# A change to a kernel

A Trainium2 kernel in Tile. Each change is traced through the code before it is run; then its result is given, and at the end why.

## The inputs

From the reference program:

~~~python
D_MODEL = 1024
BATCH = 1
SEQ = 512
DEPTH = 1
DEC_BATCH = 1
DEC_SEQ = 32
PAST_LEN = 128
CHUNK = 64
PLE_DIM = 256
M_HEADS = 4
M_INNER = 2 * D_MODEL
M_HD = M_INNER // M_HEADS
CONV_W = 4
H_EXPAND = 128
H_WIDTH = D_MODEL
H_HEADS = H_WIDTH // H_EXPAND
IN_SIZES = (M_INNER, M_INNER, M_INNER, M_HEADS, M_HEADS, H_WIDTH, H_WIDTH, H_WIDTH, H_WIDTH, D_MODEL, D_MODEL)
N_IN = 3 * M_INNER + 2 * M_HEADS + 4 * H_WIDTH + 2 * D_MODEL
EPS = 1e-6
kernel_name = 'mlstm_hgrn2_gated_stream_step'
_drawn_inputs = setup_inputs
def setup_inputs(seed: int = 0) -> dict:
    key = jax.random.key(seed)
    ks = jax.random.split(key, 32)
    nrm = lambda k, s, sc: jax.random.normal(k, s, jnp.float32) * sc
    return {
        'x_prompt': nrm(ks[0], (BATCH, SEQ, D_MODEL), 1.0),
        'x_sample': nrm(ks[1], (DEC_BATCH, DEC_SEQ, D_MODEL), 1.0),
        'state_conv': nrm(ks[2], (DEPTH, DEC_BATCH, CONV_W - 1, M_INNER), 1.0),
        'state_mlstm_C': nrm(ks[3], (DEPTH, DEC_BATCH, M_HEADS, M_HD, M_HD), 0.05),
        'state_mlstm_n': nrm(ks[4], (DEPTH, DEC_BATCH, M_HEADS, M_HD), 0.05),
        'state_mlstm_m': nrm(ks[5], (DEPTH, DEC_BATCH, M_HEADS), 1.0),
        'state_hgrn': nrm(ks[6], (DEPTH, DEC_BATCH, H_HEADS, H_EXPAND, H_EXPAND), 0.1),
        'p_prompt': nrm(ks[7], (DEPTH, BATCH, SEQ, PLE_DIM), 1.0),
        'p_sample': nrm(ks[8], (DEPTH, DEC_BATCH, DEC_SEQ, PLE_DIM), 1.0),
        'norm_g': 1.0 + nrm(ks[9], (DEPTH, D_MODEL), 0.1),
        'w_in': nrm(ks[10], (DEPTH, D_MODEL, N_IN), D_MODEL ** -0.5),
        'b_ig': nrm(ks[11], (DEPTH, M_HEADS), 0.1),
        'b_fg': jnp.linspace(3.0, 6.0, M_HEADS)[None, :] + nrm(ks[12], (DEPTH, M_HEADS), 0.1),
        'conv_w': nrm(ks[13], (DEPTH, CONV_W, M_INNER), CONV_W ** -0.5),
        'conv_b': nrm(ks[14], (DEPTH, M_INNER), 0.02),
        'w_qm': nrm(ks[15], (DEPTH, M_HEADS, M_HD, M_HD), M_HD ** -0.5),
        'w_km': nrm(ks[16], (DEPTH, M_HEADS, M_HD, M_HD), M_HD ** -0.5),
        'mnorm_g': 1.0 + nrm(ks[17], (DEPTH, M_INNER), 0.1),
        'm_skip': 1.0 + nrm(ks[18], (DEPTH, M_INNER), 0.1),
        'w_brm': nrm(ks[19], (DEPTH, M_INNER, D_MODEL), M_INNER ** -0.5),
        'hgrn_lb': nrm(ks[20], (DEPTH + 1, H_WIDTH), 0.1),
        'hnorm_g': 1.0 + nrm(ks[21], (DEPTH, H_WIDTH), 0.1),
        'w_brh': nrm(ks[22], (DEPTH, H_WIDTH, D_MODEL), H_WIDTH ** -0.5),
        'w_out': nrm(ks[23], (DEPTH, D_MODEL, D_MODEL), D_MODEL ** -0.5),
        'w_ple': nrm(ks[24], (DEPTH, PLE_DIM, D_MODEL), PLE_DIM ** -0.5),
        'w_pg': nrm(ks[25], (DEPTH, D_MODEL, D_MODEL), D_MODEL ** -0.5),
        'final_g': 1.0 + nrm(ks[26], (D_MODEL,), 0.1),
    }
def setup_inputs(seed=0):
    import zlib
    import numpy as np
    out = dict(_drawn_inputs(seed))
    spreads = {}
    factors = {'state_hgrn': 8.0, 'm_skip': 3.442}
    for name, (base, spread) in spreads.items():
        noise = np.random.default_rng([zlib.crc32(name.encode()), seed]).standard_normal(out[name].shape)
        drawn = base * np.exp(spread * noise) if base else spread * noise
        out[name] = __import__('jax').numpy.asarray(drawn.astype(out[name].dtype))
    for name, factor in factors.items():
        out[name] = (out[name] * factor).astype(out[name].dtype)
    return out
~~~

## The kernel

This version passes the check below. Parts that the changes do not touch are left out, as marked.

~~~python
from contextlib import ExitStack, nullcontext
import numpy as np
import concourse.bass as bass
import concourse.tile as tile
from concourse import mybir
from concourse._compat import with_exitstack
F32 = mybir.dt.float32
F32R = mybir.dt.float32r
I32 = mybir.dt.int32
U8 = mybir.dt.uint8
AF = mybir.ActivationFunctionType
ALU = mybir.AluOpType
AX = mybir.AxisListType
P = 128
D = 1024
KD = D // P
# ... lines 17 to 20 left out
MH = 4
HD = 512
# ... lines 23 to 25 left out
VW = HD + 4
# ... lines 27 to 31 left out
GAP = 20
# ... lines 33 to 37 left out
WP = 512
# ... lines 39 to 43 left out
GW = 64
# ... lines 45 to 49 left out
EARLY = 16
# ... lines 51 to 59 left out
def hybrid_step(ctx: ExitStack, tc: tile.TileContext, a, o):
    nc = tc.nc
    V, S, G, PE = nc.vector, nc.scalar, nc.gpsimd, nc.tensor
    cp = ctx.enter_context(tc.tile_pool(name="cp", bufs=1))
    wp = ctx.enter_context(tc.tile_pool(name="wp", bufs=NPIECE))
    xp = ctx.enter_context(tc.tile_pool(name="xp", bufs=KD // 2))
    sp = ctx.enter_context(tc.tile_pool(name="sp", bufs=NSLOT))
    tp = ctx.enter_context(tc.tile_pool(name="tp", bufs=2))
    pa = ctx.enter_context(tc.tile_pool(name="pa", bufs=2, space=bass.MemoryType.PSUM))
    dr = ctx.enter_context(tc.tile_pool(name="dr", bufs=1, space=bass.MemoryType.DRAM))
    pd = ctx.enter_context(tc.tile_pool(name="pd", bufs=4, space=bass.MemoryType.PSUM))
    def slot(name, dt=F32):
        return sp.tile([P, SLOT], dt, tag="s", name=name)
    def eslot(name, dt=F32):
        return sp.tile([P, SLOT], dt, tag="e", name=name, bufs=NEVAC)
    def small(name, shape, dt=F32, bufs=2, tag=None):
        return tp.tile(shape, dt, tag=tag or name, name=name, bufs=bufs)
    def two(ap):
        return ap.rearrange("p (a b) -> p a b", a=2)
    def phalves(name):
        return [pd.tile([P, 512], F32, tag="h", name=f"{name}{b}") for b in range(2)]
    def half(b):
        return slice(b * TH, (b + 1) * TH)
    def paux(name):
        return pa.tile([P, 2, 512], F32, tag="a", name=name)
# ... lines 85 to 97 left out
        raw = wp.tile([P, WP], F32, tag="wr", name=name, bufs=NRAW)
# ... lines 99 to 101 left out
    def split_piece(raw, name, cols=WP, chunk=WP, eng=V):
        hi = wp.tile([P, WP], F32R, tag="wh", name=name + "h")
        lo = wp.tile([P, WP], F32R, tag="wl", name=name + "l")
        for c in range(0, cols, chunk):
            c = slice(c, min(c + chunk, cols))
            high = S.copy(hi[:, c], raw[:, c])
            low = eng.tensor_tensor(lo[:, c], raw[:, c], hi[:, c].bitcast(F32), ALU.subtract)
        made[name] = high, low
        return hi, lo
    def weight(src, name, cols=1024, eng=V, chunk=WP):
        raws = [(raw_piece(src[:, c : min(c + WP, cols)], f"{name}r{c}"), min(WP, cols - c)) for c in range(0, cols, WP)]
        return [split_piece(r, f"{name}{i}", n, chunk, eng) for i, (r, n) in enumerate(raws)]
# ... lines 114 to 146 left out
        for _ in range(iters):
# ... lines 148 to 168 left out
    ident = cp.tile([P, P], F32, name="ident")
# ... lines 170 to 235 left out
    uo = cp.tile([P, 16, 2, 3], F32, name="uo")
    ya_d = dr.tile([KD, P, T], F32, name="ya_d")
    ya = []
    st8 = [dict(ub=[], cc=[], cs=[], vt=[], z=[]) for _ in range(MH)]
# ... lines 240 to 254 left out
    def xf_sums(k):
        ring = f"x{int(k in (1, 2))}"
        h = xp.tile([P, 4, TH], F32R, tag=ring, name=f"xfh{k}")
        l = xp.tile([P, 4, TH], F32R, tag=ring, name=f"xfl{k}")
        u = cp.tile([P, T], F32, tag="lm", name=f"xu{k}")
        x11, x12 = u[:, one], u[:, other]
        x21, x22 = (tp.tile([P, TH], F32, tag="half", name=f"xv{k}{b}", bufs=3) for b in range(2))
        (h1, l1), (h2, l2) = ([t.bitcast(F32) for t in xs[i]] for i in (k, k + KD // 2))
        V.tensor_tensor(u, h1, l1, ALU.add)
        for b, t in enumerate((x21, x22)):
            V.tensor_tensor(t, h2[:, half(b)], l2[:, half(b)], ALU.add)
        V.tensor_tensor(x11, x11, x12, ALU.subtract)
        V.tensor_tensor(x12, x22, x12, ALU.subtract)
        V.tensor_tensor(x22, x11, x22, ALU.add)
        V.tensor_tensor(x21, x22, x21, ALU.subtract)
        S.copy(h[:, :2], two(u))
        V.tensor_tensor(l[:, :2], two(u), h[:, :2].bitcast(F32), ALU.subtract)
        S.copy(h[:, 2], x21)
        V.tensor_tensor(l[:, 2], x21, h[:, 2].bitcast(F32), ALU.subtract)
        S.mul(h[:, 3], x22, -1.0)
        V.scalar_tensor_tensor(l[:, 3], x22, -1.0, h[:, 3].bitcast(F32), ALU.mult, ALU.subtract)
        return h, l
    xf = [None] * (KD // 2)
    w_in = a["w_in"]
    class One:
# ... lines 280 to 284 left out
        def blocks(self, times):
            return [
                (
                    times[i],
                    [(self.unit, i // 2)] if i % 2 == 0 else [],
                    self.prepare(i // 2) if i % 2 == 0 else None,
                    self.run(i),
# ... lines 292 to 295 left out
        def prepare(self, i):
            def make(raw):
                if i == 0:
                    self.w = []
                self.w.append(split_piece(raw[self.unit, i], f"wi{self.unit}{i}"))
            return make
        def run(self, i):
            def go():
                if i == 0:
                    self.ps = phalves(f"d{self.unit}")
                halves = (slice(0, self.cut), slice(self.cut, T))
                for k in (2 * i, 2 * i + 1):
                    xh, xl = (self.src or xs)[k]
                    for j, (x, xx) in enumerate(((0, xh), (0, xl), (1, xh))):
                        for b, c in enumerate(halves):
                            PE.matmul(
                                self.ps[b][:, : c.stop - c.start],
                                part(self.w, k * P, P, x),
                                xx[:, c],
                                start=(k == 0 and j == 0),
                                stop=(k == KD - 1 and j == 2),
                            )
                    if k == KD - 1:
                        self.then(self.ps)
                    yield
            return go
    def plain(t):
        return t, tuple(((t[:, b * TH : (b + 1) * TH], slice(0, TH)),) for b in range(2))
    class Two:
# ... lines 325 to 331 stand in the diff
                t = self.sum_tile(name)
                nc.sync.dma_start(t, w_in[b][:, :WP])
                G.dma_start(t, w_in[u][:, i * WP : (i + 1) * WP], accum_op=ALU.add)
        def sum_tile(self, name):
            self.sums[name] = wp.tile([P, WP], F32, tag="wu", name=f"w{name}{self.unit}", bufs=NSUM)
            return self.sums[name]
        def blocks(self, times):
            a, b = self.unit, self.other
            k = self.keys
            s1 = [] if self.early else [(b, 0), (b, 1)]
            if not self.grows:
                return [
                    (times[0], [(a, 0)], self.make("a11"), self.run("a11", 0, True, self.after1), []),
                    (times[1], s1, self.make("s2"), self.run("s2", 0, False, self.after6), []),
                    (times[2], [(a, 1)], self.make("a12"), self.run("a12", 1, True, self.after2), []),
                    (times[3], [], self.make("s3"), self.run("s3", 0, False, self.after7), []),
                    (times[4], [], self.make("s1"), self.run("s1", 1, True, self.after5), []),
                    (times[5], [], self.make("a22"), self.run("a22", 0, False, self.after4), [k[1]]),
                    (times[6], [], self.make("s4"), self.run("s4", 1, False, self.after3), [k[0]]),
                ]
            return [
                (times[0], [(a, 0)], self.make("a11"), self.run("a11", 0, True, self.after1), []),
                (times[1], [(a, 1)], self.make("a12"), self.run("a12", 1, True, self.after2), []),
                (times[2], [], None, self.run("s1", 1, True, self.after5), []),
                (times[3], s1, self.make("s1", "s2"), self.run("s2", 0, False, self.after6), []),
                (times[4], [], self.make("s3"), self.run("s3", 0, False, self.after7), []),
                (times[5], [(b, 1)] if self.early else [], self.make("a22"), self.run("a22", 0, False, self.after4), [k[1]]),
                (times[6], [], self.make("s4"), self.run("s4", 1, False, self.after3), [k[0]]),
            ]
        def make(self, *forms):
            def go(raw):
                with tc.high_priority() if self.apart or self.urgent else nullcontext():
# ... lines 364 to 367 left out
        def form(self, form, raw):
# ... lines 369 to 372 left out
            if form == ("s1" if self.grows else "s2") and not self.early:
                add(self.sum_tile("s1"), raw[b, 0], raw[b, 1])
            if form == "s2":
                q["s2"] = q["s4"] = q["s1"] if self.grows else self.sum_tile("s2")
                add(q["s2"], q["s1"], raw[a, 0])
            if form == "s3" and not self.early:
# ... lines 379 to 381 left out
            if self.early and form == "s2" and not self.alone:
                G.dma_start(q["s4"], w_in[a][:, WP : 2 * WP], accum_op=ALU.add)
            elif form == "s2" if self.grows else form in ("s2", "a12") and "s2" in self.w and "a12" in self.w:
# ... lines 385 to 392 left out
        def run(self, form, half, start, after):
            def go():
                if form == "a11":
                    self.ps = phalves(f"d{self.unit}")
                    self.tiles = [d() for d in self.dests]
                ps = self.ps[half][:, :TH]
                wh, wl = self.w[form]
                for k in range(KD // 2):
                    xh, xl = self.moving(form, k)
                    c = slice(k * P, (k + 1) * P)
                    for j, (ww, xx) in enumerate(((wh, xh), (wh, xl), (wl, xh))):
                        end = k == KD // 2 - 1 and j == 2
                        PE.matmul(
                            ps, ww[:, c], xx, start=(start and k == 0 and j == 0), stop=end,
                            skip_group_check=not start,
                        )
                    if k == 1:
                        yield
                after(ps)
                yield
            return go
        def keep(self, name, ps):
            t = tp.tile([P, TH], F32, tag="half", name=f"{name}{self.unit}", bufs=3)
            with tc.high_priority():
                self.kept = S.copy(t, ps)
# ... lines 418 to 448 left out
    def pair(what, f, unit, dest, then, early=False):
        return Two(
            [((what, f + i), unit + i, lambda f=f + i: dest(f), lambda t, f=f + i: then(f, t)) for i in range(2)],
            early,
        )
    ALONE, HEAD, NEXT, PAIR = (0, 1, 2, 3), (0, 3, 1, 6, 5, 9, 11), (0, 3, 5, 6, 8, 9, 11), (0, 1, 5, 4, 6, 9, 10)
    class Pump:
        def __init__(self, todo):
            self.done, self.when, self.behind, self.pairs, self.limit, self.todo = 0, {}, None, None, None, todo
            order, base = [], 0
            for n, e in enumerate(todo):
                last = todo[n - 1] if n else None
                if isinstance(e, One):
                    times, length = ALONE, 4
# ... lines 463 to 469 stand in the diff
            first = self.ids = [x[1:3] for x in sorted(order, key=lambda x: x[:3])]
            self.begins = [(first.index((n, 0)) - LEAD, e) for n, e in enumerate(todo) if isinstance(e, Two) and e.early]
            if todo[-1].__class__ is Two:
                todo[-1].alone = True
            self.order = [b for *_, b in sorted(order, key=lambda x: x[:3])]
            for i, b in enumerate(self.order):
                for key in b[4]:
                    self.when[key] = 2 * (i + 1)
            self.loads = [r for b in self.order for r in b[1]]
            self.raw, self.loaded, self.made = {}, 0, 0
            self.rest = self.steps()
        def prepare(self, upto):
            while self.made < min(upto, self.limit or len(self.order)):
                b = self.order[self.made]
                while self.begins and self.begins[0][0] <= self.made:
                    self.begins.pop(0)[1].begin()
                if b[1]:
                    need = self.loads.index(b[1][-1]) + 1
                    for u, i in self.loads[self.loaded : need + RAWAHEAD]:
                        self.raw[u, i] = raw_piece(w_in[u][:, i * WP : (i + 1) * WP], f"wi{u}r{i}")
                    self.loaded = max(self.loaded, min(need + RAWAHEAD, len(self.loads)))
                if b[2]:
                    after = self.pairs if isinstance(self.todo[self.ids[self.made][0]], Two) and self.pairs else self.behind
                    with tc.issue_after(after.ins) if after is not None else nullcontext():
                        b[2](self.raw)
                self.made += 1
        def steps(self):
            for i, b in enumerate(self.order):
                self.prepare(i + 1 + AHEAD)
                yield from b[3]()
        def clear(self, n):
            while True:
                i = (self.done + n) // 2
                begun = {x for x, _ in self.ids[:i]} & {x for x, _ in self.ids[i:]}
                if (self.done + n) % 2 == 0 and len(begun) < 2:
                    return n
                n += 1
        def to(self, n):
            while self.done < n:
                next(self.rest, None)
                self.done += 1
        def run(self, chain):
            for n in chain:
                self.to(self.done + n)
        def end(self):
            for _ in self.rest:
                pass
    def conv_first(ft, ub):
        G.tensor_copy(uo[:, ft, 0, :], ub[:, 547:550])
        G.tensor_copy(uo[:, ft, 1, :], ub[:, 32:35])
# ... lines 520 to 541 left out
    def fill(h):
        def value(f, t):
            st8[h]["vt"][f] = t
        def gate(f, t):
            act = S.activation(t[:, :T], t[:, :T], AF.Silu)
            st8[h]["z"][f] = (t, act)
# ... lines 548 to 566 left out
        todo = []
# ... lines 568 to 578 left out
    def stage_gates(fg, ig):
        ct = tp.tile([P, T + NS], F32, tag="bc", name="rst")
        rst = ct[:MH, :T]
        ct = tp.tile([P, T + NS], F32, tag="bc", name="d0")
        d0 = ct[:MH, :T]
        S.activation(fg, fg, AF.Identity, bias=gv[:, 1:2])
# ... lines 585 to 588 left out
        S.activation(e, e, AF.Ln, bias=1.0)
# ... lines 590 to 616 left out
        S.activation(em, em, AF.Exp, scale=-1.0)
# ... lines 618 to 622 left out
        nm_d = dr.tile([MH, T + NS], F32, name="nm_d")
# ... lines 624 to 635 left out
    def stage_cols(rr, wl, em, r3s):
        pc = paux("cols")
        srcs = [(rr[i], b) for i in range(NB) for b in range(NB - i)] + [(wl, b) for b in range(NB)] + [(em, b) for b in range(NB)]
        for i, (r, b) in enumerate(srcs):
            PE.transpose(pc[:, 0, 4 * i : 4 * i + 4], r[:, NS + b * P : NS + (b + 1) * P], ident[:MH, :MH])
        for i, r in enumerate(r3s):
            PE.transpose(pc[: 3 * NS, 1, 4 * i : 4 * i + 4], r, ident[:MH, :MH])
        col = cp.tile([P, 18, MH], F32, name="col")
        V.tensor_copy(col.rearrange("p a b -> p (a b)"), pc[:, 0, :72])
        cols = cp.tile([3 * NS, 3, MH], F32, name="cols")
        V.tensor_copy(cols.rearrange("p a b -> p (a b)"), pc[: 3 * NS, 1, :12])
        combo = {}
        for i in range(NB):
            for b in range(NB - i):
                combo[(b, b + i)] = len(combo)
        return col, cols, combo
    def decay_rows(h):
        bc = tp.tile([P, T + NS], F32, tag="bc", name=f"bc{h}")
        nc.sync.dma_start(bc, nm_d[h : h + 1, :].to_broadcast([P, T + NS]))
        return bc
    def stage_decay(h, bc=None, after=None):
        bc = bc or decay_rows(h)
        d01 = [slot(f"dm{h}0"), slot(f"dm{h}1")]
        d2 = slot(f"dm{h}2")
        dj = [d01[0][:, 0:512], d01[1][:, 0:384], d2[:, 0:256], d2[:, 256:384]]
        ds = d2[: 3 * NS, 384 : 384 + NS]
        for j in range(NB):
            V.tensor_tensor(dj[j][:, :P], bc[:, NS + j * P : NS + (j + 1) * P], cmask, ALU.add)
        V.tensor_tensor(ds, bc[: 3 * NS, :NS], cmask3, ALU.add)
        for j in range(NB):
            for i in range(j, NB):
                d = dj[j][:, (i - j) * P : (i - j + 1) * P]
                src = d if i == j else bc[:, NS + i * P : NS + (i + 1) * P]
                with tc.issue_after(after.ins) if after is not None else nullcontext():
                    S.activation(d, src, AF.Exp, bias=col[:, combo[(j, i)], h : h + 1])
        decayed = S.activation(ds, ds, AF.Exp, bias=cols[:, 0, h : h + 1])
        wi = cp.tile([P, NS], F32, name=f"wi{h}")
        G.tensor_copy(wi, bc[:, T : T + NS])
        st8[h].update(dj=dj, ds=ds, wi=wi, decayed=decayed)
    def triple(src, name, after=None):
        t = small(name, [P, KH, 3, NS], bufs=1)
        for f in range(KH):
            with tc.issue_after(after.ins) if after is not None else nullcontext():
                last = G.tensor_copy(t[:, f], src[f][:, :NS].rearrange("p (o t) -> p o t", o=1).to_broadcast([P, 3, NS]))
        return t.rearrange("p f o t -> p f (o t)"), last
    def stage_k(h):
        cs = st8[h]["cs"]
        kf, ks = [], []
        for u in range(2):
            w = st8[h].pop(f"wk{u}", None) or weight(a["w_km"][h, u], f"wk{h}{u}", eng=V if h else G)
            for f in range(2):
                acc = dense(w, f * P, 256, P, cs, f"k{h}{u}{f}")
                t = eslot(f"kf{h}{u}{f}")
                for b in range(2):
                    read = S.mul(t[:, half(b)], acc[b], HD**-0.5)
                if u == 0:
                    first = read
                kf.append(t)
                kh, kl = slot(f"kh{h}{u}{f}", F32R), slot(f"kl{h}{u}{f}", F32R)
                n = NP - P if h else NP
                S.copy(kh[:, :n], t[:, NS : NS + n])
                V.tensor_tensor(kl[:, :n], t[:, NS : NS + n], kh[:, :n].bitcast(F32), ALU.subtract)
                ks.append((kh, kl))
        ksm, copied = triple(kf, "ksm")
        st8[h].update(kf=kf, ks=ks, ksm=ksm, copied=copied)
        return first
    def stage_q(h, u):
        t = st8[h]
        if u == 0:
            t.update(qs=[], qf=small("qf", [P, KH * NS]), qw=small("qw", [P, KH, NS]))
            if h:
                t["qx"] = small("qx", [P, KH, P], bufs=1, tag="kws")
        with tc.high_priority() if u and not h else nullcontext():
            w = t.pop("wq", None) or weight(a["w_qm"][h, u], f"wq{h}{u}")
        for f in range(2):
            acc = dense(w, f * P, 256, P, t["cs"], f"q{h}{u}{f}")
            i = u * 2 + f
            qh, ql = [eslot(f"q{n}{h}{i}", F32R) for n in "hl"] if h else pair_tile(f"q{i}", 1)
            S.copy(t["qf"][:, i * NS : (i + 1) * NS], acc[0][:, :NS])
            for b in range(2):
                with tc.high_priority():
                    read = S.copy(qh[:, half(b)], acc[b])
                    low = V.tensor_tensor(ql[:, half(b)], acc[b], qh[:, half(b)].bitcast(F32), ALU.subtract)
            if h:
                S.copy(t["qx"][:, i], acc[1][:, TH - P :])
            t["qs"].append((qh, ql))
        if u and h:
            with tc.issue_after(read.ins):
                S.activation(small("silu", [1, 2]), ident[:1, :2], AF.Silu)
        t["read"] = read
        return low
    def stage_scores(h):
# ... lines 728 to 733 left out
        for j in range(NB):
            pn = paux(f"sc{h}{j}")
# ... lines 736 to 756 left out
            with tc.high_priority():
                S.copy(sh, dj[j])
                low = V.tensor_tensor(sl, dj[j], sh.bitcast(F32), ALU.subtract)
            st.append((sh, sl))
        pn = paux(f"scs{h}")
# ... lines 762 to 773 left out
        st8[h].update(st=st, dss=dss)
        return low
    def memory(h, f, kw, vv, pool=paux, after=None):
        pn = pool(f"C{h}{f}")
        pn = pn if isinstance(pn, list) else [pn[:, 0], pn[:, 1]]
# ... lines 779 to 812 left out
    def mchain(h, pump):
        t = st8[h]
        kf, ksm, wi = t["kf"], t["ksm"], t["wi"]
        kw = []
        for b in range(NB):
            yield 4 if h else 1
            pt = paux(f"kt{h}{b}")
            for f in range(KH):
                PE.transpose(pt[:, 0, f * P : (f + 1) * P], kf[f][:, NS + b * P : NS + (b + 1) * P], ident)
            kh, kl = slot(f"kwh{h}{b}", F32R), slot(f"kwl{h}{b}", F32R)
            wc = col[:, 10 + b, h : h + 1]
# ... lines 824 to 827 left out
        yield 4 if h else 2
        pt = paux(f"kts{h}")
        for f in range(KH):
            PE.transpose(pt[: 3 * NS, 0, f * P : (f + 1) * P], ksm[:, f], ident)
        kws = small("kws", [3 * NS, HD], F32R, bufs=1)
        wc = cols[:, 1, h : h + 1]
        with tc.high_priority():
            S.mul(kws, pt[: 3 * NS, 0, :], wc)
            lo = slice(2 * NS, 3 * NS)
            low = V.scalar_tensor_tensor(kws[lo], pt[lo, 0, :], wc[lo], kws[lo].bitcast(F32), ALU.mult, ALU.subtract)
        c0 = [eslot(f"c0{h}{f}") for f in range(KH)]
        for f in range(KH):
            t["c0"] = nc.sync.dma_start(c0[f][:, :VW], a["C0"][h, f])
        if h == 0:
            vv, vs = t["vv"], t["vs"]
        else:
            yield max(0, max(pump.when["v", f] for f in range(KH)) - pump.done)
            vt = t["vt"]
            vv = []
            for b in range(NB):
                yield 1
                pt = paux(f"vt{h}{b}")
                for f in range(KH):
                    PE.transpose(pt[:, 0, f * P : (f + 1) * P], vt[f][:, NS + b * P : NS + (b + 1) * P], ident)
# ... lines 852 to 861 left out
                vv.append((vh, vl))
            yield 1
            pt = paux(f"vts{h}")
            vsm, copied = triple(vt, "vsm", t["copied"])
            for f in range(KH):
                PE.transpose(pt[: 3 * NS, 0, f * P : (f + 1) * P], vsm[:, f], ident)
            vs = small("vs", [3 * NS, VW], F32R, bufs=1)
            with tc.high_priority():
                S.copy(vs[:, :HD], pt[: 3 * NS, 0, :])
            G.tensor_copy(vs[:, HD:VW], vone)
            lo = slice(NS, 2 * NS)
            with tc.high_priority():
                low = V.tensor_tensor(vs[lo, :HD], pt[lo, 0, :], vs[lo, :HD].bitcast(F32), ALU.subtract)
        yield 3
        def new_memory(f, g):
            pn = pd.tile([P, 512], F32, tag="h", name=f"Cs{h}{f}{g}")
            v = slice(g * VH, (g + 1) * VH)
            PE.matmul(pn[:, :VH], kws[:, f * P : (f + 1) * P], vs[:, v], start=True, stop=True)
            with tc.high_priority():
                V.scalar_tensor_tensor(c0[f][:, v], c0[f][:, v], wi[:, NS - 1 : NS], pn[:, :VH], ALU.mult, ALU.add)
            if g:
                nc.sync.dma_start(o["Cs"][h, f], c0[f][:, :VW])
        parts = [(f, g) for f in range(KH) for g in range(2)]
        st, dss, qw = (t[k] for k in ("st", "dss", "qw"))
        def sample():
            pn = paux(f"nm{h}{NB}")
            for g in range(2):
                v = slice(g * VH, (g + 1) * VH)
                for f in range(KH):
                    PE.matmul(pn[f * NS : (f + 1) * NS, g, :VH], qw[:, f], c0[f][:, v], start=True, stop=f > 0)
                PE.matmul(pn[:NS, g, :VH], dss, vs[:, v], start=False, stop=True)
            ysm = eslot(f"y{h}{NB}")
            with tc.high_priority():
                first = S.copy(two(ysm[:, :VW]), pn[:, :, :VH])
                for f in range(1, KH):
                    last = V.tensor_tensor(
                        two(ysm[:NS, :VW]), pn[f * NS : (f + 1) * NS, :, :VH], two(ysm[:NS, :VW]), ALU.add
                    )
            return ysm, first, last
        if h < MH - 1:
            ysm, read, last = sample()
            if h == 0:
                with tc.issue_after(last.ins):
                    for k in (1, 2):
                        xf[k] = xf_sums(k)
            yield 1 if h else 2
        if h == MH - 1:
            for b in range(NB):
                for i in range(2):
                    nc.sync.dma_start(kv_d[b, i, :, :HD], kw[b][i][:, :HD].bitcast(F32))
                    nc.sync.dma_start(kv_d[NB + b, i, :, :VW], vv[b][i][:, :VW].bitcast(F32))
        else:
            for f in range(KH):
                for _ in memory(h, f, kw, vv, after=read):
                    pass
                new_memory(*parts.pop(0))
        stt = small("stat", [P, NB + 1, 2])
        den = small("den", [P, NB + 1])
        emc = small("emc", [P, NB + 1])
# ... lines 921 to 923 left out
        V.tensor_copy(emc[:, :NB], col[:, 14:18, h])
        V.tensor_copy(emc[:NS, NB : NB + 1], cols[:NS, 2, h : h + 1])
        def numbers(i, p, y):
            bs = small("bs", [P, 6])
# ... lines 928 to 933 left out
        for i in range(NB):
            pn = paux(f"nm{h}{i}")
            for j in range(i + 1):
                for q, (x, y) in enumerate(((0, 0), (0, 1), (1, 0))):
                    for g in range(2):
                        PE.matmul(
                            pn[:, g, :VH],
                            st[j][x][:, (i - j) * P : (i - j + 1) * P],
                            vv[j][y][:, g * VH : (g + 1) * VH],
# ... lines 943 to 948 left out
            with tc.high_priority():
                S.copy(two(y[:, :VW]), pn[:, :, :VH])
                numbers(i, P, y)
            yb.append(y)
            if i == 0 and h == MH - 1:
                ysm, *_ = sample()
                numbers(NB, NS, ysm)
            if i == 1 and h == MH - 1:
                yield 1
        yb.append(ysm)
        n5 = NB + 1
        with tc.high_priority():
# ... lines 961 to 963 left out
            vr, rs = small("vr", [P, n5]), small("rs", [P, n5])
# ... lines 965 to 969 left out
            mrs = small("mrs", [P, n5])
            V.scalar_tensor_tensor(mrs, stt[:, :, 0], -1.0, rs, ALU.mult, ALU.mult)
            for i in range(n5):
                p = P if i < NB else NS
                y = yb[i][:p, :HD]
                if i % 2:
                    S.activation(y, y, AF.Identity, scale=rs[:p, i : i + 1], bias=mrs[:p, i : i + 1])
                else:
                    V.tensor_scalar(y, y, stt[:p, i, 0:1], rs[:p, i : i + 1], ALU.subtract, ALU.mult)
        hs = []
        for f in range(KH):
# ... lines 981 to 987 stand in the diff
                PE.transpose(pt[:, 0, b * P : (b + 1) * P], yb[b][:, f * P : (f + 1) * P], ident)
            PE.transpose(pt[:, 1, :P], yb[NB][:, f * P : (f + 1) * P], ident)
            c, (z, act) = t["cc"][f], t["z"][f]
            with tc.issue_after(act.ins):
                S.mul(c[:, :T], c[:, :T], vcol(V_SK + ft))
            g = vcol(V_MG + ft)
            with tc.high_priority():
                V.scalar_tensor_tensor(c[:, NS:T], pt[:, 0, :], g, c[:, NS:T], ALU.mult, ALU.add)
# ... lines 996 to 1000 left out
    def stage_br(h, after=None):
        hs = st8[h]["hs"]
        if h == 0:
            with tc.issue_after(made["hm3"][0].ins):
                conv(1)
        adds = []
        for u in range(4):
            first = after if u == 0 else adds[2 * u - 2] if h == MH - 1 and u > 1 else None
            if h == 0 and u < 2:
                first = st8[0]["c0"]
            with tc.issue_after(first.ins) if first is not None else nullcontext():
                w = weight(a["w_brm"][h, u], f"wbm{h}{u}")
            for f in range(2):
                y = eslot(f"y{h}{u}{f}")[:, :T]
# ... lines 1015 to 1027 left out
            if h + 1 < MH and len(st8[h + 1]["cc"]) < KH:
                conv(h + 1)
        st8[h].clear()
        return made[f"wbm{h}31"][1]
    lb, lc = cp.tile([P, HH], F32, name="lb"), cp.tile([P, HH], F32, name="lc")
    def hgrn_bounds(decayed, after):
        l0, l1 = vec[:, V_LB : V_LB + HH], vec[:, V_LB + HH : V_LB + 2 * HH]
        lm, le = small("lbm", [P, HH]), small("lbe", [P, 2, HH])
        with tc.issue_after(after.ins):
            V.tensor_tensor(lm, l0, l1, ALU.max)
            V.tensor_tensor(le[:, 0, :], l0, lm, ALU.subtract)
            V.tensor_tensor(le[:, 1, :], l1, lm, ALU.subtract)
        with tc.issue_after(decayed.ins):
            S.activation(le, le, AF.Exp)
        def rest():
            V.tensor_tensor(lm, le[:, 0, :], le[:, 1, :], ALU.add)
            V.reciprocal(lm, lm)
            V.tensor_tensor(lb, le[:, 0, :], lm, ALU.mult)
            V.tensor_tensor(lc, le[:, 1, :], lm, ALU.mult)
        return rest
    def level_masks():
        lmask, smask = masks()
        sxt = small("sxt", [P, P + 2 * NS], bufs=1, tag="vsm")
        nc.sync.dma_start(sxt, a["sxt"])
        for i, c in enumerate(LEVELS):
            V.tensor_scalar(
                lmask[:, i, : 2 * P].rearrange("p (b t) -> p b t", b=2),
                sxt[:, :P].rearrange("p (o t) -> p o t", o=1).to_broadcast([P, 2, P]),
                float(c),
                None,
                ALU.is_ge,
            )
        V.tensor_scalar(smask, sxt[:, P : P + NS], 0.5, None, ALU.is_ge)
        V.tensor_scalar(lmask[:, QUADS, 2 * P :], sxt[:, P + NS :], 0.5, None, ALU.is_ge)
        return lmask, smask
    with tc.manual_schedule(engines={mybir.EngineType.Activation, mybir.EngineType.DVE, mybir.EngineType.PE}):
# ... lines 1064 to 1066 left out
        for _ in range(WARM):
# ... lines 1068 to 1131 left out
        def norm_low(k):
            return V.tensor_tensor(xs[k][1], xt[k][:, :T], xs[k][0].bitcast(F32), ALU.subtract)
        cc, cs, vv0 = [], [], []
        def silu():
# ... lines 1136 to 1196 left out
        pump = Pump(fill(0))
        for k in range(KD):
            if k == 1:
# ... lines 1200 to 1206 left out
                gates = stage_gates(fg, ig)
                next(gates)
                value_weight()
                value_weight()
                next(gates)
# ... lines 1212 to 1214 left out
            if k == 2:
                value_weight()
                norm_low(0)
                norm_low(1)
                norm(2)
                norm(3)
                norm_low(2)
                pump.prepare(1)
                norm_low(3)
                pump.prepare(3)
# ... lines 1225 to 1242 left out
        pump.prepare(5)
        value_out()
        value_out()
        pump.prepare(7)
        pump.limit = 8
        norm(4)
        norm_low(4)
        norm(5)
        st8[0]["wk0"] = weight(a["w_km"][0, 0], "wk00")
        norm_low(5)
        norm(6)
        norm(7)
        st8[0]["wk1"] = weight(a["w_km"][0, 1], "wk01")
        vs0 = small("vs", [3 * NS, VW], F32R, bufs=1)
        with tc.issue_after(summed.ins):
            G.tensor_copy(vs0[:, HD:VW], vone)
    def sample_values():
        vsum = slot("vsum")[:NS, :HD]
        S.copy(vsum, vq[:NS, 0, :])
        for j in range(1, NB):
            V.tensor_tensor(vsum, vq[j * NS : (j + 1) * NS, 0, :], vsum, ALU.add)
        for i in (0, 2):
            S.mul(vs0[i * NS : (i + 1) * NS, :HD], vsum, r[:NS, 0:1])
# ... lines 1266 to 1324 stand in the diff
    def view(t, off, dims):
        base = t[:, 0:T]
        return bass.AP(base.tensor, base.offset + off, [list(base.ap[0])] + [list(d) for d in dims])
    chunks = ((slice(P, 2 * P), 1, 0), (slice(0, P), 0, 0), (slice(HB, HB + P), 0, 1), (slice(HB + P, T), 1, 1))
    csmp = slice(NA, HB)
    hs = [dict() for _ in range(HH)]
    gbs, yas, gated = [None] * KD, [None] * KD, {}
    def units():
        def both(h):
            if "both" not in hs[h]:
                t = sp.tile([P, 2, SLOT], F32, tag="d", name=f"hkq{h}", bufs=2)
                hs[h].update(both=(t[:, 0], t[:, 1]), pair=t)
            return hs[h]["both"]
        def forget(h, raw):
            lbc, lcc = lb[:, h : h + 1], lc[:, h : h + 1]
            tf, kk = eslot(f"tf{h}"), both(h)[0]
# ... lines 1341 to 1345 left out
            hs[h].update(tf=tf, kk=kk, kq=raw)
        def query(h, qq):
            tf, kk, kq = (hs[h][k] for k in ("tf", "kk", "kq"))
            q0 = eslot(f"q0{h}")
# ... lines 1350 to 1355 left out
            hs[h].update(q0=q0, qq=qq)
        def behind(h, then, t):
            if h:
                then(h, t)
            else:
                later.append(lambda: then(h, t))
        def value_tile(h):
            t = eslot(f"hi{h}")
# ... lines 1364 to 1369 left out
        def gate(h, t):
            sg = slot(f"sg{h}")
            S.activation(sg[:, :T], t[:, :T], AF.Sigmoid)
            V.tensor_tensor(t[:, :T], t[:, :T], sg[:, :T], ALU.mult)
            hs[h]["gg"] = t
# ... lines 1375 to 1383 left out
        for h in range(HH):
            first = Two(
                [
                    (("q", h), 48 + h, lambda h=h: plain(both(h)[1]), lambda t, h=h: behind(h, query, t)),
                    (
                        ("f", h),
                        56 + h,
                        lambda h=h: plain((slot if h else eslot)(f"kq{h}")),
                        lambda t, h=h: behind(h, forget, t),
                    ),
                ],
                h > 0,
                h == 0,
# ... lines 1397 to 1409 stand in the diff
                pair("gb", f, 88 + f, lambda f: plain(eslot(f"gb{f}")), merge_b, True),
# ... lines 1411 to 1416 stand in the diff
            out=out, in_=x, compare_op=ALU.is_gt, fill=0.0, base=0, pattern=[[-sign, n]], channel_multiplier=sign
        )
    def chain(h):
        tf, kk, q0, qq, kq, ii = (hs[h][k] for k in ("tf", "kk", "q0", "qq", "kq", "ii"))
        at = tp.tile([P, NA + P], F32, tag="bc", name=f"at{h}")
        G.memset(at, 0.0)
        snap = small("snap", [P, 2, QUADS, NS], bufs=1, tag="ksm")
        dg = small("dg", [P, 5])
# ... lines 1425 to 1428 left out
        for li, c in enumerate(LEVELS):
            smp = li == QUADS
            n = HB if smp else NA
            km = tp.tile([P, NA], F32, tag="vs", name=f"km{h}{c}", bufs=1)
            pump.behind = held[-1] if held else None
            with tc.high_priority():
                low = S.copy(
# ... lines 1436 to 1440 left out
            held.append(low)
            yield STEPS[li]
            pn = paux(f"pl{h}{c}")
            for b in range(2):
                out, dims = pn[:, 0, b * P : (b + 1) * P], ((2 * c, P // (2 * c)), (HB + c, 2), (1, c))
# ... lines 1446 to 1448 left out
            if smp:
                PE.matmul(pn[:, 0, NA:HB], kk[:, NA : NA + P], qq[:, csmp], start=True, stop=True)
                ks, qs = (snap[:, i].rearrange("p l t -> p (l t)") for i in range(2))
                PE.matmul(pn[:, 1, :P], ks, qs, start=True, stop=True)
# ... lines 1453 to 1456 left out
            with tc.high_priority():
                for t, lo, m, first, _ in sides:
# ... lines 1459 to 1461 left out
                    d = bass.AP(
                        t.tensor, t.offset + 1 - first, [list(t.ap[0]), [2 * first - 1, 2], [2, m], [0, c]]
# ... lines 1464 to 1468 left out
                else:
                    for t, _, m, _, o_ in sides:
                        V.tensor_tensor(tn[:, o_ : o_ + m], t[:, ::2], t[:, 1::2], ALU.mult)
                V.copy_predicated(at[:, :n], lmask[:, li, :n], pn[:, 0, :n])
                if smp:
                    for i in range(QUADS):
                        d = slice(i * NS, (i + 1) * NS)
                        V.copy_predicated(at[d, NA:HB], smask[d], pn[d, 1, d])
# ... lines 1477 to 1480 left out
            if li == 0:
                yield 1
                pn = paux(f"pd{h}")
# ... lines 1484 to 1522 left out
        yield 2
        pu = paux(f"su{h}")
# ... lines 1525 to 1541 left out
        sn = small("sn", [P, P], tag="qf")
        V.scalar_tensor_tensor(sn, s0, tsmp, pu[:, 1, :P], ALU.mult, ALU.add)
        nc.sync.dma_start(o["Ss"][h], sn)
        yield 2
        po = paux(f"ho{h}")
# ... lines 1547 to 1556 left out
        hv, hr = small("hv", [P, 5]), small("hr", [P, 5])
        osq = small("osq", [P, P], bufs=1, tag="vsm")
        for b in range(NB):
            S.activation(osq, ov[:, b * P : (b + 1) * P], AF.Square, accum_out=hv[:, b : b + 1])
        S.activation(osq, osb, AF.Square, accum_out=hv[:, NB : NB + 1])
# ... lines 1562 to 1571 left out
        hs[h].update(ov=ov, osb=osb)
    def finish(h):
        ov, osb, gg = (hs[h][k] for k in ("ov", "osb", "gg"))
        pt = paux(f"hoT{h}")
        for b, (_, _, j) in enumerate(chunks):
            PE.transpose(pt[:, 0, b * P : (b + 1) * P], ov[:, b * P : (b + 1) * P], ident if j else anti)
        PE.transpose(pt[:, 1, :P], osb, anti)
        g = vcol(V_HG + h)
        ob = slot(f"ob{h}")
        V.scalar_tensor_tensor(ob[:, NS:T], pt[:, 0, :], g, gg[:, NS:T], ALU.mult, ALU.mult)
# ... lines 1582 to 1593 stand in the diff
        for h in range(HH):
            pump.to(pump.when["i", h])
            pump.run(chain(h))
        pump.to(pump.done + 16)
        finish(HH - 1)
        pump.end()
    ps_, ple = [], []
    for k in range(2):
        t = slot(f"p{k}")
        nc.sync.dma_start(t[:, :T], a["pT"][k])
        with tc.issue_after(gated[KD // 2 + k].ins):
            ps_.append(split(t[:, :T], f"ps{k}"))
    def ple_units(n):
        for f in range(len(ple), len(ple) + n):
            w = weight(a["w_ple"][f], f"wple{f}", cols=2 * P)
            acc = dense(w, 0, P, P, ps_, f"ple{f}")
            t = eslot(f"pleo{f}")
# ... lines 1611 to 1614 left out
    obs = [psplit(t[:, :T], f"os{h}", h // (KD // 2)) for h, t in enumerate(obf)]
    ple_units(2)
    ys = xs
    for f in range(KD):
        w = weight(a["w_brh"][f], f"wbh{f}")
# ... lines 1620 to 1629 left out
    for f in range(KD):
        t = slot(f"h1{f}")
        nc.sync.dma_start(t[:, :T], a["xT"][f, :, :T])
        w = weight(a["w_out"][f], f"wo{f}")
# ... lines 1634 to 1639 left out
    kw, vv = xs[:NB], xs[NB:]
    blocks = ((0, P), (P, P), (2 * P, TH - 2 * P))
    def pg_unit(b, f):
        c = slice(b * TH, (b + 1) * TH)
        w = weight(a["w_pg"][f], f"wp{b}{f}")
        ps = pd.tile([P, 512], F32, tag="h", name=f"pg{b}{f}")[:, :TH]
# ... lines 1646 to 1650 left out
        t = eslot(f"pg{b}{f}")
# ... lines 1652 to 1676 left out
    with tc.manual_schedule(engines={mybir.EngineType.PE}):
# ... lines 1678 to 1690 left out
        for _ in range(TAIL[0]):
            next(rest)
        r = rms_cols(squares[1], blocks, "r11")
        for _ in range(TAIL[1]):
            next(rest)
        norm_out(1, norm_bcast(1, r))
        for _ in rest:
# ... lines 1698 to 1705 left out
def _sxt():
# ... lines 1707 to 1709 left out
    last = (p < NS) & (p > u) & ((p ^ u) >= NS // 2)
    return np.concatenate([p ^ t, band, last], axis=1).astype(np.float32)
def kernel(**inputs):
# ... lines 1713 to 1717 left out
    gate = np.zeros((D, GW), np.float32)
# ... lines 1719 to 1764 left out
    ins = {k: nc.dram_tensor("in_" + k, v.shape, mybir.dt.from_np(v.dtype), kind="ExternalInput").ap() for k, v in arrays.items()}
# ... lines 1766 to 1783 left out
~~~

## The check

Each version is built for the chip and then run in the instruction-level simulator with its race detector on. The run must end, and the outputs must be finite and agree with the reference within bounds. A version can fail by a data race, a semaphore race, a deadlock, NaN or inf, wrong values, a read of memory that it has not written, or a refusal by the build. The simulator fills memory that was never written with NaN and refuses most reads of bytes that still belong to an earlier tile. Tile gives a tile its slot at its first write; tiles of one tag take their slots in the order in which the code first writes them, while other ready work may be reordered; a deadlock over slots is found when the kernel is built.

## Change 1, to the kernel above

~~~diff
--- before.py
+++ after.py
@@ -325,7 +325,7 @@
         def __init__(self, outs, early=False, apart=False):
             self.keys, (self.unit, self.other), self.dests, self.thens = zip(*outs)
             self.sums, self.w, self.t, self.late, self.early, self.apart = {}, {}, {}, None, early, apart
-            self.grows, self.alone, self.urgent, self.kept = early or apart, False, False, None
+            self.grows, self.alone, self.urgent, self.gap, self.kept = early or apart, False, False, False, None
         def begin(self):
             a, b = self.unit, self.other
             for name, u, i in (("s1", b, 1), ("s3", a, 0)):
@@ -463,7 +463,7 @@
                 elif not e.grows:
                     times, length = NEXT if isinstance(last, Two) else HEAD, 7
                 else:
-                    times, length = PAIR, 11 if e.apart else 7
+                    times, length = PAIR, 11 if e.gap else 7
                 for i, b in enumerate(e.blocks(times)):
                     order.append((base + b[0], n, i, b))
                 base += length
@@ -981,7 +981,7 @@
             while parts:
                 yield 4
                 new_memory(*parts.pop(0))
-            yield max(GAP - (16 if h == MH - 1 else 0 if h else 4) if f == 0 else 1 if h else 2, pump.when["z", f] - pump.done)
+            yield max(GAP - (6 if h == MH - 1 else 0 if h else 4) if f == 0 else 1 if h else 2, pump.when["z", f] - pump.done)
             ft = h * KH + f
             pt = paux(f"yt{ft}")
             for b in range(NB):
@@ -1266,59 +1266,7 @@
         V.scalar_tensor_tensor(
             vs0[NS : 2 * NS, :HD], vsum, r[:NS, 0:1], vs0[:NS, :HD].bitcast(F32), ALU.mult, ALU.subtract
         )
-    with tc.manual_schedule(engines={mybir.EngineType.PE}):
-        for h in range(MH):
-            if h:
-                stage_decay(h)
-            else:
-                st8[0].update(vv=vv0, vs=vs0, cc=cc, cs=cs)
-                pump.to(EARLY)
-                st8[0]["last"] = st8[0]["copies"][1]
-                with tc.issue_after(st8[0]["last"].ins):
-                    next(gates)
-                    norm_low(6)
-                    norm_low(7)
-            kread = stage_k(h)
-            if h == 0:
-                st8[0]["wq"] = weight(a["w_qm"][0, 0], "wq00")
-                with tc.issue_after(kread.ins):
-                    *_, (nm_d, *rows) = gates
-            stage_q(h, 0)
-            if h == 0:
-                with tc.issue_after(st8[0]["read"].ins):
-                    sample_values()
-                with tc.issue_after(st8[0]["last"].ins):
-                    for k in (0, 3):
-                        xf[k] = xf_sums(k)
-                col, cols, combo = stage_cols(*rows)
-                bc0 = decay_rows(h)
-                pump.limit = 9
-                pump.prepare(9)
-            low = stage_q(h, 1)
-            if h == 0:
-                stage_decay(h, bc0, st8[0]["read"])
-                lower_bounds = hgrn_bounds(st8[0]["decayed"], low)
-                with tc.issue_after(st8[0]["decayed"].ins):
-                    S.activation(small("silu", [1, 2]), ident[:1, :2], AF.Silu)
-                pump.limit = None
-                pump.behind = low
-                pump.to(EARLY + 2)
-            else:
-                pump = Pump(fill(h))
-                pump.to(2)
-            low = stage_scores(h)
-            if h == 0:
-                pump.pairs = low
-                with tc.issue_after(low.ins):
-                    lower_bounds()
-            pump.run(mchain(h, pump))
-            pump.end()
-            if h < MH - 1:
-                last = stage_br(h)
-            if h == 0:
-                with tc.issue_after(last.ins):
-                    lmask, smask = level_masks()
-    nc.scalar.dma_start(o["u"], uo)
+    obf, held, later = [], [], []
     NA = NP // 2
     def unrev(t):
         return t[:, HB - 1 :: -1]
@@ -1397,13 +1345,15 @@
             )
             first.alone = h == 1
             yield first
-            yield Two(
+            second = Two(
                 [
-                    (("g", h), 72 + h, lambda h=h: plain(eslot(f"hg{h}")), lambda t, h=h: gate(h, t)),
+                    (("g", h), 72 + h, lambda h=h: plain(eslot(f"hg{h}")), lambda t, h=h: behind(h, gate, t)),
                     (("i", h), 64 + h, lambda h=h: value_tile(h), lambda t, h=h: value(h, t)),
                 ],
                 True,
             )
+            second.gap = h == 0
+            yield second
         for f in range(0, KD, 2):
             for e in (
                 pair("ga", f, 80 + f, lambda f: plain(eslot(f"ga{f}")), merge_a, True),
@@ -1411,6 +1361,63 @@
             ):
                 e.alone = True
                 yield e
+    with tc.manual_schedule(engines={mybir.EngineType.PE}):
+        for h in range(MH):
+            if h:
+                stage_decay(h)
+            else:
+                st8[0].update(vv=vv0, vs=vs0, cc=cc, cs=cs)
+                pump.to(EARLY)
+                st8[0]["last"] = st8[0]["copies"][1]
+                with tc.issue_after(st8[0]["last"].ins):
+                    next(gates)
+                    norm_low(6)
+                    norm_low(7)
+            kread = stage_k(h)
+            if h == 0:
+                st8[0]["wq"] = weight(a["w_qm"][0, 0], "wq00")
+                with tc.issue_after(kread.ins):
+                    *_, (nm_d, *rows) = gates
+            stage_q(h, 0)
+            if h == 0:
+                with tc.issue_after(st8[0]["read"].ins):
+                    sample_values()
+                with tc.issue_after(st8[0]["last"].ins):
+                    for k in (0, 3):
+                        xf[k] = xf_sums(k)
+                col, cols, combo = stage_cols(*rows)
+                bc0 = decay_rows(h)
+                pump.limit = 9
+                pump.prepare(9)
+            low = stage_q(h, 1)
+            if h == 0:
+                stage_decay(h, bc0, st8[0]["read"])
+                lower_bounds = hgrn_bounds(st8[0]["decayed"], low)
+                with tc.issue_after(st8[0]["decayed"].ins):
+                    S.activation(small("silu", [1, 2]), ident[:1, :2], AF.Silu)
+                pump.limit = None
+                pump.behind = low
+                pump.to(EARLY + 2)
+            else:
+                pump = Pump(fill(h) + (list(units()) if h == MH - 1 else []))
+                if h == MH - 1:
+                    pump.limit = pump.when["g", 0] // 2
+                pump.to(2)
+            low = stage_scores(h)
+            if h == 0:
+                pump.pairs = low
+                with tc.issue_after(low.ins):
+                    lower_bounds()
+            if h==3: print("TODO",len(pump.order)*2,pump.when)
+            pump.run(mchain(h, pump))
+            print("PUMPDONE",h,pump.done)
+            if h < MH - 1:
+                pump.end()
+                last = stage_br(h)
+            if h == 0:
+                with tc.issue_after(last.ins):
+                    lmask, smask = level_masks()
+    nc.scalar.dma_start(o["u"], uo)
     def triangle(out, x, sign):
         n = x.shape[-1]
         G.affine_select(
@@ -1582,12 +1589,9 @@
         V.scalar_tensor_tensor(ob[:, :NS], pt[:, 1, P - NS : P], g, gg[:, :NS], ALU.mult, ALU.mult)
         obf.append(ob)
         hs[h].clear()
-    obf, held, later = [], [], []
     with tc.manual_schedule(engines={mybir.EngineType.PE}):
-        pump = Pump(list(units()))
-        pump.limit = pump.when["q", 0] // 2
-        pump.to(pump.when["q", 0])
-        stage_br(MH - 1, pump.todo[0].kept)
+        pump.to(pump.when["g", 0])
+        stage_br(MH - 1, pump.todo[5].kept)
         for then in later:
             then()
         pump.limit = None
~~~

### Trace

1. The diff, in order.
 - `Two.__init__`: adds `gap`, False by default. No buffer.
 - `Pump.__init__`: the length of a grown pair is 11 on `e.gap` instead of `e.apart`. It alters block order only.
 - `mchain`: the wait before the first output feature of head 3 goes from `GAP - 16` to `GAP - 6`. It alters how many pump steps the chain takes.
 - The head loop is moved below `units`; `obf, held, later` move above it.
 - `units`: the `g` output goes through `behind`; the second pair is named, and head 0's gets `gap`.
 - Head loop: head 3's pump holds `fill(3)` followed by all of `units()`, with `pump.limit = pump.when["g", 0] // 2`; `pump.end()` is skipped for head 3; two prints are added. Tags touched: `e`, `s`, `d`, `wu`, `wr`, `wh`, `wl`, `half`, and PSUM tag `h`.
 - After the loop: no new pump; `pump.to(pump.when["g", 0])`; `stage_br` takes `pump.todo[5].kept`.

2. Are the names bound before use? `units()` is called at h = 3, after `hs`, `gbs`, `gated`, `lb`, `lc`, `view` and `chunks`. `later` and `held` are bound at the old loop's place. `NA` and `csmp` come before the new loop. `triangle` is defined later, but the printed part of `units` does not name it. In `mchain` and `stage_br`, `hs` is local. The names close on the printed lines.

3. What does `behind(h, gate, t)` do at h = 0? It runs `later.append(lambda: then(h, t))`, and `for then in later: then()` calls it after `stage_br(MH - 1, ...)`. The closure's `then` is the parameter of `behind`, not the loop variable. So the Sigmoid and multiply for `hg0` are issued before `pump.run(chain(h))` and `finish`. The tile `hg0` stays in tag `e` meanwhile. Ordering is Tile's work.

4. What does `todo[5]` denote? `fill(3)` builds its list in lines left out. Head 3 has `v` and `z` for four features each, and `pair` covers two, which gives four entries. Then index 4 is the `q`/`f` pair and index 5 the `g`/`i` pair of head 0, so the new index fits four entries. If `kept` were None, `stage_br` falls to `nullcontext()`.

5. Block order for head 3. Each `Two` has seven blocks. Entries 0 to 3 have bases 0, 7, 14, 21. Entry 4 (`apart`, no longer length 11) has base 28 and length 7. Entry 5 has base 35 and `gap`, length 11, so entry 6 starts at 46. With `PAIR = (0, 1, 5, 4, 6, 9, 10)`, entry 5's last block, which carries `k[0] = ("g", 0)`, sits at 45. Every block of entries 0 to 5 is at 45 or less, and every block of entry 6 onwards at 46 or more. So `g` ends block 6 · 7 = 42: `when["g", 0] = 2 * 42 = 84`, and `pump.limit = 42`.

6. What happens if the pump goes beyond step 84? `prepare` loops `while self.made < min(upto, self.limit or len(self.order))`, so `made` stops at 42 and blocks 0 to 41 have weights. `steps` has no such bound: `self.prepare(i + 1 + AHEAD)` then `yield from b[3]()`. `Two.run` yields twice per block (at `k == 1` and after `after(ps)`), so step 85 enters block 42, the first of entry 6. Its `go` does `wh, wl = self.w[form]` with form `a11`. `self.w` starts as `{}`, and the block's `make` is called only from `prepare`. The question becomes whether head 3's chain takes the pump past 84.

7. Count `mchain(3, pump)`; `pump.run` does `self.to(self.done + n)`.
 - `pump.to(2)` gives done = 2.
 - Four trips of `yield 4` over `b`: 6, 10, 14, 18. The `kts` step, `yield 4`: 22.
 - Wait on `when["v", f]`: with `v` in entries 0 and 1, entry 1 ends at time 18 under `NEXT`, after the 14 blocks of the first two entries and the two of entry 2 at 14 and 17. That is 16 blocks, step 32. Done = 32. If `v` stood later in the list, the wait would be longer.
 - Four `yield 1` for `vt`: 36; `yield 1` before `vts`: 37; `yield 3`: 40.
 - For h = 3 the branch that pops a part per feature is skipped (`if h == MH - 1` writes `kv_d` instead), so `parts` keeps 4 · 2 = 8 entries. At `i == 1`, `yield 1`: 41.
 - `while parts: yield 4`, eight trips: 45, 49, ..., 73.
 - First feature: `max(GAP - 6, when["z", 0] - done)` with `GAP = 20` is at least 14. Done = 87.

8. So step 85 falls within that wait. The remaining three features give `1` each: 90. Under the old `GAP - 16` the same count ends at 77 and then 80. Then the pump held only `fill(3)`, 28 blocks or 56 steps, and `next(self.rest, None)` absorbed the excess. Now the generator is not exhausted at 56, since all units follow.

9. Could left-out lines change the count? Extra yields only raise it. A pop of `parts` within lines 921 to 923 or 943 to 948 would lower it by 4 per part; one pop gives 83 at the first feature and 86 at the end, two give 79 and 82. The printed lines show no pop there. As a cross-check, heads 1 and 2 keep four parts: 2 + 20, 32, 40, 41, 57, then 20 and three single steps, ending at 80. The old subtraction of 16 at head 3 offsets precisely four further parts at four steps each, which agrees with eight parts remaining.

10. What is the failure like? `self.ps = phalves(...)` and `self.tiles` run, then the lookup of `a11` raises a missing key while the kernel is traced. No instruction stream is finished, so the simulator is never reached.

11. Remaining places. Head 0's units now claim `e` slots (`kq0`, `hg0`, `hi0`) and the `d` slot before `stage_br(3)` claims its `y3..` tiles, and `hg0` is held at least until `later` runs. `NEVAC` and the frees of `c0`, `y` and `z` are partly unseen, so a slot cycle is possible but cannot be shown. PSUM tag `h` has four bufs, shared by `Cs` tiles and at most two open units. Each `Cs` tile is read under `high_priority` directly after its matmul, and nothing printed makes that circular. `pump.to(84)` after the loop would do nothing with done at 90.

12. Weighing: the overrun of the prepare limit follows from printed counts on every schedule and is met at build time, before any slot question. The forecast is that the build stops when head 3's chain drives the pump into a block whose weights the limit kept from being made. The doubt lies in the left-out lines that might pop parts, and after that in a slot deadlock.

Verdict before the run: the build refuses it (chance of passing: 27 in 100).

### Result

The version deadlocked.

~~~text
DeadlockException: Deadlock detected!
Tile at2_9881 (needed by I-9882, InstMemset from kernel.py::1429) is waiting for a slot of tag 'bc' of pool 'tp' (bufs=2); all of that tag's slots are held by at0_8899, at1_9407.
Tile Cs331_8278 (needed by I-8279, InstMatmult from kernel.py::879) is waiting for a slot of tag 'h' of pool 'pd' (bufs=4); all of that tag's slots are held by d460_7866, d461_7867, d480_8199, d481_8200.
Tile wa1172h_8312 (needed by I-8314, InstTensorCopy from kernel.py::107) is waiting for a slot of tag 'wh' of pool 'wp' (bufs=5); all of that tag's slots are held by wa2246h_8195, ws148h_8249, ws248h_8254, ws348h_8292, ws446h_8217.
Tile wbm30r0_8586 (needed by I-8587, InstDMACopy from kernel.py::99) is waiting for a slot of tag 'wr' of pool 'wp' (bufs=8); all of that tag's slots are held by wi49r0_8245, wi49r1_8310, wi56r1_7994, wi64r1_8243, wi72r0_8131, wi72r1_8171, wi73r0_8330, wi73r1_8508.
Tile ws173_8918 (needed by I-8919, InstDMACopy from kernel.py::333) is waiting for a slot of tag 'wu' of pool 'wp' (bufs=5); all of that tag's slots are held by ws148_8247, ws149_8453, ws172_8237, ws349_8456, ws372_8240.
If the tiles on a line above must be live at the same time, raise bufs= for their tag or give some of them another tag.
  line 1771, in kernel: with tile.TileContext(nc) as tc:
~~~

## Trying a fix

`Cs331` waits on tag `h`, whose four slots are `d460`, `d461`, `d480` and `d481`. PE order is fixed, so the matmuls that would close those halves stand behind `Cs331`. Entry 3 (unit 46) keeps both halves open until block 28 ends at step 58. Entry 4 (unit 48) opens one half at block 25 and, since `PAIR` puts `a12` second, the other at block 27, step 55. From 55 to 57 no slot is left. Counting `yield 4` from 41, four remaining parts land at 45, 49, 53 and 57, so left-out lines likely pop the other four. Appending `units()` to head 3's pump brought entry 4 there. The `wh`, `wr`, `wu` and `bc` lines look like followers of the stalled PE. The last part must precede step 55; shorter waits before head 3's parts do that without lengthening the chain towards `pump.limit`.

~~~diff
--- before.py
+++ after.py
@@ -980,5 +980,5 @@
         for f in range(KH):
             while parts:
-                yield 4
+                yield 3 if h == MH - 1 else 4
                 new_memory(*parts.pop(0))
             yield max(GAP - (6 if h == MH - 1 else 0 if h else 4) if f == 0 else 1 if h else 2, pump.when["z", f] - pump.done)
~~~

The parts now fall at 44, 47, 50 and 53, where entries 3 and 4 hold at most three `h` slots, and `d481` follows at 55 once `Cs331` is read. The features then end near 70, below 84, so the limit holds. Heads 0 to 2 keep their counts. What remains is a slot fault the first one hid: `hg0`, `kq0` and `hi0` take `e` slots before `stage_br(3)`, and `NEVAC` is not printed. That keeps the odds moderate. Chance of passing: 60 in 100.

The patched version passed the check.

The run confirms that shorter waits let the build order the kernel and the checks pass; it was not run on a chip. The patch cures the fault, giving up one pump step before each remaining part. "The last part must precede step 55" is too strong: from step 58 a slot is free again, and `yield pump.clear(4)` before that part alone would move it to step 60, where only one pair is begun. The start at 41, the four pairs of the fill and the four popped parts rest on left-out lines.

## Why change 1 failed

The rule comes from the code and the message: tag `h` has `bufs=4`, each open `Two` takes two through `phalves`, and under `manual_schedule` PE keeps the written order. A `Cs` tile first written while two pairs hold all four slots waits on matmuls written behind it.

In the earlier kernel head 3's pump held only the fill, so from step 47 only the last pair's tiles were open, leaving two slots; the units came in a new `Pump` after the chain.

On a chip. The build stops while the instructions are being ordered, so no program exists and nothing reaches a chip.

The trace in hindsight. Step 11 went wrong: "nothing printed makes that circular". It counted two open units against four bufs, making four, then weighed only how soon a `Cs` tile is read, not whether its first write could get a slot. Step 7's own count puts `Cs` matmuls at 45, 49, 53, 57 and on to 73, and 57 falls where all four tiles hold their slots. `clear`, with `len(begun) < 2`, was a printed hint that two open units matter.

Steps 7 to 10 were false as a forecast; step 6's reading of the limit holds, but its condition was not met. The message shows `at2`, so tracing passed head 3's chain and reached ordering: no missing key stopped it. Step 7's last `Cs` at 73 also disagrees with the message, since by the printed order unit 46 ends at step 60. `Cs331` is the last part, so step 7's eight remaining parts were too many; four popped in left-out lines would end the failing version's chain at 74, not 90. Step 9's cross-check rested on the constant in `GAP - 16`, which proves no count of parts. Step 12's claim that the overrun follows "on every schedule" and comes "before any slot question" falls with it, as does step 11's done at 90. The patched version keeps the same `pump.limit` and passes.

To carry over. When two work lists are joined into one interleaved pump, count the PSUM tiles of every pair open at each seam, plus any tile the chain first writes there, against the tag's `bufs`. With a fixed PE order, a tile beyond that count waits on matmuls written behind it.
